# A change to a kernel

A Trainium2 kernel in Tile. Each change is traced through the code before it is run; then its result is given, and at the end why.

## The inputs

From the reference program:

~~~python
D_MODEL = 1024
BATCH = 1
SEQ = 1024
DEPTH = 2
EPS = 1e-6
ROPE_THETA = 10000.0
MASK_VALUE = -1e30
DN_HEADS = 4
DN_DK = 128
DN_DV = 128
DN_CONV = 4
DN_CHUNK = 64
SC_CHANNELS = 512
SC_CONV = 3
HG_HEADS = 4
HG_DK = 128
HG_DV = 128
HG_CHUNK = 64
SWA_PATTERNS = ((128, 1), (512, 4), (2048, 16))
SWA_HEADS = 4
SWA_DH = 128
FFN_HIDDEN = -(-8 * D_MODEL // (3 * 256)) * 256
DN_W = DN_HEADS * DN_DK
DN_VW = DN_HEADS * DN_DV
AB_SPLITS = (2 * DN_W + DN_VW, DN_VW, DN_HEADS, DN_HEADS, SC_CHANNELS, SC_CHANNELS, SC_CHANNELS)
AB_IN = sum(AB_SPLITS)
AB_OUT = DN_VW + SC_CHANNELS
HG_W = HG_HEADS * HG_DK
HG_VW = HG_HEADS * HG_DV
SWA_W = len(SWA_PATTERNS) * SWA_HEADS * SWA_DH
CD_SPLITS = (HG_W, HG_W, HG_VW, HG_VW, SWA_W, SWA_W, SWA_W)
CD_IN = sum(CD_SPLITS)
CD_OUT = HG_VW + SWA_HEADS * SWA_DH
N_EVEN = (DEPTH + 1) // 2
N_ODD = DEPTH // 2
kernel_name = 'hybrid_deltanet_shortconv_hgrn2_dilated_swa'
_drawn_inputs = setup_inputs
def setup_inputs(seed: int = 0) -> dict:
    key = jax.random.key(seed)
    keys = iter(jax.random.split(key, 24))
    f32 = jnp.float32
    def dense(shape, fan_in):
        return jax.random.normal(next(keys), shape, f32) * (fan_in ** -0.5)
    def gain(shape):
        return 1.0 + 0.02 * jax.random.normal(next(keys), shape, f32)
    x = jax.random.normal(next(keys), (BATCH, SEQ, D_MODEL), f32)
    norm_mix_g = gain((DEPTH, D_MODEL))
    norm_ffn_g = gain((DEPTH, D_MODEL))
    norm_final_g = gain((D_MODEL,))
    ab_w_in = dense((N_EVEN, D_MODEL, AB_IN), D_MODEL)
    dn_conv_w = dense((N_EVEN, DN_CONV, 2 * DN_W + DN_VW), DN_CONV)
    dn_a_log = jnp.log(jax.random.uniform(next(keys), (N_EVEN, DN_HEADS), f32, 1.0, 16.0))
    dt = jnp.exp(jax.random.uniform(next(keys), (N_EVEN, DN_HEADS), f32, math.log(1e-3), math.log(1e-1)))
    dn_dt_bias = dt + jnp.log(-jnp.expm1(-dt))
    dn_norm_g = gain((N_EVEN, DN_DV))
    sc_conv_w = dense((N_EVEN, SC_CONV, SC_CHANNELS), SC_CONV)
    ab_w_out = dense((N_EVEN, AB_OUT, D_MODEL), AB_OUT)
    cd_w_in = dense((N_ODD, D_MODEL, CD_IN), D_MODEL)
    hg_lower_bounds = 0.1 * jax.random.normal(next(keys), (N_ODD, HG_W), f32)
    hg_norm_g = gain((N_ODD, HG_DV))
    cd_w_out = dense((N_ODD, CD_OUT, D_MODEL), CD_OUT)
    ffn_w_gate = dense((DEPTH, D_MODEL, FFN_HIDDEN), D_MODEL)
    ffn_w_up = dense((DEPTH, D_MODEL, FFN_HIDDEN), D_MODEL)
    ffn_w_down = dense((DEPTH, FFN_HIDDEN, D_MODEL), FFN_HIDDEN)
    return {'x': x, 'norm_mix_g': norm_mix_g, 'norm_ffn_g': norm_ffn_g, 'norm_final_g': norm_final_g,
            'ab_w_in': ab_w_in, 'dn_conv_w': dn_conv_w, 'dn_a_log': dn_a_log, 'dn_dt_bias': dn_dt_bias,
            'dn_norm_g': dn_norm_g, 'sc_conv_w': sc_conv_w, 'ab_w_out': ab_w_out,
            'cd_w_in': cd_w_in, 'hg_lower_bounds': hg_lower_bounds, 'hg_norm_g': hg_norm_g,
            'cd_w_out': cd_w_out, 'ffn_w_gate': ffn_w_gate, 'ffn_w_up': ffn_w_up, 'ffn_w_down': ffn_w_down}
def setup_inputs(seed=0):
    import zlib
    import numpy as np
    out = dict(_drawn_inputs(seed))
    spreads = {}
    factors = {'norm_ffn_g': 3.262, 'norm_final_g': 2.998, 'dn_norm_g': 7.178, 'hg_norm_g': 8.0}
    for name, (base, spread) in spreads.items():
        noise = np.random.default_rng([zlib.crc32(name.encode()), seed]).standard_normal(out[name].shape)
        drawn = base * np.exp(spread * noise) if base else spread * noise
        out[name] = jnp.asarray(drawn.astype(out[name].dtype))
    for name, factor in factors.items():
        out[name] = (out[name] * factor).astype(out[name].dtype)
    return out
~~~

## The kernel

This version passes the check below. Parts that the changes do not touch are left out, as marked.

~~~python
from contextlib import ExitStack
import numpy as np
import concourse.bass as bass
import concourse.tile as tile
from concourse import mybir
from concourse._compat import with_exitstack
F32 = mybir.dt.float32
F32R = mybir.dt.float32r
I32 = mybir.dt.int32
AF = mybir.ActivationFunctionType
ALU = mybir.AluOpType
PSUM = bass.MemoryType.PSUM
DRAM = bass.MemoryType.DRAM
MULT, ADD, SUB, MAX, MIN = ALU.mult, ALU.add, ALU.subtract, ALU.max, ALU.min
# ... lines 15 to 40 left out
def hybrid_trunk_kernel(ctx: ExitStack, tc: tile.TileContext, x_t, w_all, w_down, w_ba, vecs, c_f, c_i, c_rope, out):
    nc = tc.nc
    V, S, G, T = nc.vector, nc.scalar, nc.gpsimd, nc.tensor
# ... lines 44 to 52 left out
    ring = ctx.enter_context(pool("ring", side="right"))
# ... lines 54 to 67 left out
    onec = const.tile([P, 8], F32, name="onec")
    V.memset(onec, 1.0)
# ... lines 70 to 80 left out
        return ring.tile([P, 2, DM], F32R, tag="w", name="w", bufs=4)
# ... lines 82 to 85 left out
            raw = ring.tile([P, DM], F32, tag="raw", name="raw", bufs=2)
# ... lines 87 to 108 left out
    class Trunk:
# ... lines 110 to 126 left out
        def piece(self, half, d, eng=None, cols=ALL, n=None):
# ... lines 128 to 139 left out
            else:
                (eng or G).tensor_tensor(a, a, q, op=ADD)
        def rms(self, half, cols=ALL, between=lambda: None):
# ... lines 143 to 155 left out
            G.tensor_tensor(r, v, mhalf[:, 0:n], op=ALU.pow)
# ... lines 157 to 188 left out
    class Up:
        early = False
        def __init__(self, layer, left):
# ... lines 192 to 197 left out
            self.x, self.y, self.z, self.u2, self.g1, self.c22 = {}, {}, {}, {}, {}, {}
# ... lines 199 to 202 left out
        def raw(self, kind, f, spare=False):
            t = self.left.tile([P, DM], F32, tag="spare", name="raw", bufs=1) if spare else \
                ring.tile([P, DM], F32, tag="raw", name="raw", bufs=2)
# ... lines 206 to 225 left out
        def sums(self, a, b):
            s = self.left.tile([P, DM], F32, tag="s", name="ws", bufs=1)
            G.tensor_tensor(s[:, HT:], b[:, :HT], b[:, HT:], op=ADD)
            G.tensor_tensor(s[:, :HT], s[:, HT:], a[:, :HT], op=SUB)
            return s
        def sums_late(self, a, b, s):
            G.tensor_tensor(b[:, :HT], a[:, :HT], b[:, :HT], op=SUB)
            G.tensor_tensor(a[:, HT:], a[:, HT:], s[:, :HT], op=SUB)
# ... lines 234 to 251 left out
        def snap(self, f):
            g = self.g1[f] = self.gate()
# ... lines 254 to 257 left out
        def gate11(self, f):
            S.activation(self.g1[f], self.g1[f], AF.Silu)
# ... lines 260 to 276 left out
        def add22(self, f):
            c = self.c22[f] = self.kept(f >= 3, "c22")
# ... lines 279 to 282 left out
        def end21(self, f, t4):
# ... lines 284 to 286 left out
            V.tensor_tensor(h, self.g1.pop(f), x, op=MULT)
            dma(self.hid[0, f], h)
            self.tiles[f] = [h]
        def end12(self, f, b22):
# ... lines 291 to 296 left out
            G.tensor_tensor(h, h, self.c22.pop(f), op=MULT)
# ... lines 298 to 406 left out
                return ring.tile([P, DM], F32, tag="raw", name="raw", bufs=2)
# ... lines 408 to 468 left out
        def turn(self, tr, row, b11, b21, hx, close, left, right):
# ... lines 470 to 477 left out
            u0, g0 = (ring.tile([P, DM], F32, tag="raw", name="raw", bufs=2) for _ in range(2))
# ... lines 479 to 491 left out
            sub(G, u0[:, :HT], g0[:, :HT], u0[:, :HT])
            sub(G, g0[:, HT:], g0[:, HT:], s[:, :HT])
# ... lines 494 to 513 left out
                    if c is lo:
                        between()
            def high(t, src, cs=(lo, hi)):
                for c in cs:
                    S.copy(t[0][:, c, :], src[:, c, :])
            def rest(t, src):
                for c in (lo, hi):
                    sub(V, t[1][:, c, :], src[:, c, :], t[0][:, c, :].bitcast(F32))
            tr.scale(1, row, pb, (0,))
            g = [self.snap(0)]
            low = self.prepared(0, u0, "s3", "a22")
            s = self.left.tile([P, DM], F32, tag="s", name="ws", bufs=1)
            sub(G, s[:, HT:], ga[:, HT:], sa[:, :HT])
            tr.scale(1, row, pb, (1, 2, 3))
            self.upper(a1)
            comb(t1, a0, a1, a0)
            low()
            u1 = self.raw("u", 1)
            tr.scale(1, row, pb, range(KH, KT))
            low = self.prepared(0, g0, None, "s4")
            low()
            u2 = self.raw("u", 2)
            sub(G, u1[:, :HT], ga[:, :HT], u1[:, :HT])
            rest(t1, a0)
            self.p5(0, t1, psm())
            self.p5(1, t1, psm())
            g.append(self.snap(1))
            comb(t2, a0, b1, a0)
            rest(t2, a0)
            self.add11(0, g[0])
            g.append(self.snap(2))
            high(b22, b1)
            V.tensor_tensor(sa[:, HT:], u2[:, :HT], u2[:, HT:], op=ADD)
            sub(V, sa[:, :HT], sa[:, HT:], w2[:, :HT])
            low = self.prepared(2, sa, "s2", "s1")
            sub(G, w2[:, HT:], w2[:, HT:], sa[:, :HT])
            sub(G, u2[:, :HT], w2[:, :HT], u2[:, :HT])
            self.p6(0, t2)
            comb(t3, a1, b1, a1, low)
            self.p6(1, t2)
            rest(t3, a1)
            self.p5(2, t1, psg())
            low = self.prepared(1, u1, "s3", "a22")
            comb(t4, b0, b0, a0, low)
            self.p6(2, t2)
            rest(t4, b0)
            rest(b22, b1)
            close()
            self.right = right("up")
            self.ends((ga, sa, s), u2, w2, g, t3, t4, b22)
            return b22, t3, t4
        def upper(self, b12):
            pass
        def ends(self, one, u2, w2, g, t3, t4, b22):
            s1 = one[2]
            us = [self.take()]
            self.first = [self.hidden()]
            self.p7(0, t3)
            self.add22(0)
            us.append(self.take())
            self.right.tile([P, 32], F32, name="pad")
            self.p7(1, t3)
            self.add22(1)
            self.add11(1, g[1])
            self.gate11(0)
            self.gate11(1)
            low = self.prepared(1, s1, None, "s4", us[0])
            low()
            low = self.prepared(2, u2, "s3", "a22", us[1])
            low()
            self.add11(2, g[2])
            self.part(2, w2, None, "s4")
            a, b = self.raw("g", 3), self.raw("u", 3)
            low = self.prepared(3, a, "a11", "a12")
            self.end(0, t4, b22)
            low()
            s = self.sums(a, b)
            self.w3 = a, b, s
            self.gate11(2)
            self.end(1, t4, b22)
# ... lines 594 to 601 stand in the diff
            self.qk = {f[1:]: dr.tile([2, P, 2, HT], F32, name=f"qk{i}") for i, f in enumerate(self.HEADS) if f[0] == "k"}
            self.bkq = {(h, half): dr.tile([3, P, HT], F32, name=f"bkq{h}{half}") for h in range(4) for half in range(2)}
            self.b12 = dr.tile([P, KH, HT], F32, name="b12")
            self.units = {f: {} for f in range(n)}
            self.x, self.y, self.z, self.u2, self.g1, self.c22 = {}, {}, {}, {}, {}, {}
            self.snaps = self.right = None
        def src(self, kind, f):
            f = self.HEADS[f]
            if f[0] == "k":
                return w_all[W_AT["cd", (16 if kind == "g" else 28) + f[1] * 4 + f[2]]]
            return w_all[W_AT["cd", (4 if kind == "g" else 0) + f[1]]]
        def upper(self, b12):
            dma(self.b12, b12)
        def bounds(self, hp):
            self.lb, self.omlb = hp.tile([P, 4], F32, name="lb"), hp.tile([P, 4], F32, name="omlb")
            es2 = hp.tile([P, 8], F32, name="lbe")
            e, s2 = es2[:, 0:4], es2[:, 4:8]
            raw = vec[:, R_LB:R_LB + 4]
            V.tensor_tensor(e, raw, raw, op=SUB)
            S.activation(e, e, AF.Exp)
            V.reciprocal(s2, e)
            V.tensor_tensor(e, e, s2, op=MULT)
            V.tensor_tensor(self.lb, e, e, op=SUB)
            V.tensor_scalar(self.omlb, self.lb, -1.0, 1.0, op0=MULT, op1=ADD)
        def turned(self):
            return self.right.tile([P, HT], F32, tag="r", name="r", bufs=2)
        def done(self, f, i, half, c, psum=False):
            kind = self.HEADS[f]
            if kind[0] == "k":
                return self.roped(self.qk[kind[1:]][i, :, half], kind[1], half, c, psum)
            if i == 0:
                return self.forget(self.bkq[kind[1], half], kind[1], c)
            return self.query(self.bkq[kind[1], half], c, psum)
        def roped(self, dst, p, half, c, psum):
            t = slice(half * HT, (half + 1) * HT)
            r = self.turned()
            S.copy(r[0:64], c[64:128])
            S.copy(r[64:128], c[0:64])
            G.tensor_tensor(r, r, self.rope[:, 1, t], op=MULT)
            V.tensor_tensor(c, c, self.rope[:, 0, t], op=MULT)
            yield
            if p == 0:
                d = r if psum else c
                V.tensor_tensor(d, c, r, op=ADD)
            else:
                n = (None, 4, 16)[p]
                d = self.scratch("d")
                V.tensor_tensor(d.rearrange("p (r i) -> p i r", r=n), c.rearrange("p (i r) -> p i r", r=n),
                                r.rearrange("p (i r) -> p i r", r=n), op=ADD)
            dma(dst, d)
# ... lines 652 to 660 stand in the diff
            G.tensor_tensor(d, r, c, op=MULT)
            yield
            S.activation(r, c, AF.Ln, scale=self.omlb[:, h:h + 1], bias=self.lb[:, h:h + 1])
            S.activation(d, d, AF.Copy, scale=self.omlb[:, h:h + 1])
            dma(dst[1], d)
            yield
            for j in range(4):
                t = slice(j * P, (j + 1) * P)
                V.tensor_tensor_scan(c[:, t], onec[:, 0:1].to_broadcast([P, P]), r[:, t], 0.0, op0=MULT, op1=ADD)
            dma(dst[0], c)
            yield
        def query(self, dst, c, psum):
            r = self.turned()
            S.activation(r, c, AF.Tanh, scale=0.5)
            yield
            d = r if psum else c
            V.scalar_tensor_tensor(d, r, 1.0, c, op0=ADD, op1=MULT)
            dma(dst[2], d)
            yield
        def add22(self, f):
            c = self.c22[f] = self.kept(f >= 2, "c22")
            S.copy(c, self.x[f])
            V.tensor_tensor(c, c, self.z[f], op=ADD)
        def row2(self, f, t4):
            x = self.x.pop(f)
            self.prod(x, f, "a22", t4, first=False)
            return self.done(f, 1, 0, x, True)
        def row1(self, f, b22):
            z = self.z.pop(f)
            self.prod(z, f, "s4", b22, first=False)
            del self.units[f]
            h = self.u2.pop(f)
            V.tensor_tensor(h, h, z, op=ADD)
            return self.done(f, 0, 1, h)
        def ends(self, one, u2, w2, g, t3, t4, b22):
            us = [self.take()]
            self.rope = self.right.tile([P, 2, T_LEN], F32, name="rope")
            dma(self.rope, c_rope)
            us.append(self.take())
            self.right.tile([P, 32], F32, name="pad")
            self.p7(0, t3)
            self.add22(0)
            self.p7(1, t3)
            self.add22(1)
            self.add11(1, g[1])
            low = self.prepared(1, one[2], None, "s4", us[0])
            low()
            g0 = self.done(0, 0, 0, self.g1.pop(0))
            next(g0)
            low = self.prepared(2, u2, "s3", "a22", us[1])
            low()
            self.add11(2, g[2])
            next(g0)
            self.part(2, w2, None, "s4")
            a, b = self.raw("g", 3), self.raw("u", 3)
            low = self.prepared(3, a, "a11", "a12")
            g1 = self.done(1, 0, 0, self.g1.pop(1))
            next(g1)
            x0 = self.row2(0, t4)
            low()
            next(g1)
            next(x0)
            s = self.sums(a, b)
            self.w3 = a, b, s
            z0 = self.row1(0, b22)
            next(x0)
            next(z0)
            c0 = self.done(0, 1, 1, self.c22.pop(0))
            x1 = self.row2(1, t4)
            next(z0)
            next(c0)
            next(x1)
# ... lines 733 to 739 stand in the diff
                b22, t3, t4 = self.turn(tr, row, b11, b21, hx, close, left, right)
            t1, t2 = self.t12
            n, self.tail = len(self.HEADS), iter(())
            with tc.manual_schedule(engines={E.PE, E.DVE, E.Activation, E.Pool, E.SP}):
                self.p7(2, t3)
                for f in range(3, n):
                    self.pair(f, n, b11, b21, b22, t1, t2, t3, t4)
            return [[b11, b21], [t1, b22]]
        def pair(self, f, count, b11, b21, b22, t1, t2, t3, t4):
            n = f + 1
            more = n < count
            self.p1(f, b11)
            self.add22(f - 1)
            c = self.done(f - 1, 1, 1, self.c22.pop(f - 1))
            if f == 3:
                a, b, s = self.w3
                self.sums_late(a, b, s)
                self.part_b(3, s)
            else:
                self.part_d(f, self.a)
            if more:
                an = self.raw("g", n, n % 3 == 1) if f == 3 else self.next
                if f > 3:
                    bn = self.raw("u", n, n % 3 == 2)
            else:
                low = [self.left.tile([P, DM], F32, tag=t, name="raw", bufs=1) for t in ("spare", "s")]
                for i, raw in enumerate(low):
                    dma(raw.rearrange("p (k t) -> p k t", k=2), self.b12[:, 2 * i:2 * i + 2])
                raws = [ring.tile([P, DM], F32, tag="raw", name="raw", bufs=2) for _ in range(2)]
                for i, raw in enumerate(raws):
                    dma(raw, w_all[W_AT["cd", 8 + i]])
            next(c)
            self.p2(f, b21, psm())
            g = self.snap(f)
            next(self.tail, None)
            if f == 3:
                bn = self.raw("u", n)
                self.part_c(3, b)
                self.part_d(3, a)
            next(c)
            self.add11(f, g)
            next(self.tail, None)
            if more:
                s = self.sums(an, bn)
            g = self.done(f, 0, 0, self.g1.pop(f))
            next(g)
            x = self.row2(f - 1, t4)
# ... lines 787 to 826 stand in the diff
            next(x)
            next(z)
            self.first = []
            for raw in raws:
                self.first.append(unit())
                split(self.first[-1][:, 0, :], self.first[-1][:, 1, :], raw)
            next(z)
            next(z, None)
    def down(layer, up, tr, hx, hr, src, step, after):
        NK = NF // 2
        places = iter("hhxxxx" "hhhhxx" "hhxxxx" "hhhhxx" "hhxxxx" "xxhhhh")
        x = [up.bank, psm(), psm(), psm()]
        z = [psg(), psg(), psu(), psu()]
        def weights(src, n):
            w = unit()
            raw = ring.tile([P, DM], F32, tag="raw", name="raw", bufs=2)
            dma(raw[:, 0:n], src)
            split(w[:, 0, 0:n], w[:, 1, 0:n], raw[:, 0:n])
            return w
        def operand(src, i):
            n = min(2, NK - 2 * i)
            p, b = (hx, 6) if next(places) == "x" else (hnp, 8)
            q = p.tile([P, KH, HT], F32R, tag="hn", name="hidq", bufs=b)
            raw = hr.tile([P, 2, HT], F32, tag="hr", name="hr", bufs=2)
            dma(raw[:, 0:n], src[2 * i:2 * i + n].rearrange("f p t -> p f t"))
            split(q[:, 0:n, :], q[:, 2:2 + n, :], raw[:, 0:n])
            return q
        def add(half, d, o, cols=ALL, done=True):
            h = tr.at(half, d)[:, cols]
            with tc.high_priority(offset=100):
                V.tensor_tensor(h, h, o[:, cols], op=ADD)
            if done:
                after(half, d, cols)
        def last(part, d):
            a, b = slice(0, HT // 2), slice(HT // 2, HT)
            with tc.manual_schedule(engines={mybir.EngineType.PE}):
                oa, ob = psu(), psm()
                part(oa, range(NK), a)
                add(1, d, oa, a)
                part(ob, range(3), b)
                r = tr.rms(1, a)
                part(ob, range(3, 7), b)
                scaled(1, a, tr.spread(r))
                part(ob, range(7, NK), b)
                add(1, d, ob, b)
                scaled(1, b, tr.spread(tr.rms(1, b)))
        def s1_done(q):
            if layer == 1 and q == 3:
                add(1, q, z[q], done=False)
        def s3_done(q):
            add(1, q + 4, x[q], done=False)
            add(1, q + 4, z[q])
        wd, sd = w_down[layer], up.sums_d
        b1, b2 = slice(0, NK), slice(NK, NF)
        products = (
            (wd[0, 0], up.hid[0, b1], x, True, lambda q: add(0, q, x[q], done=False)),
            (wd[0, 1], up.hid[0, b2], z, True, lambda q: add(0, q, z[q])),
            (sd[3], up.ts[0], z, True, s1_done),
            (sd[0], up.ts[1], x, False, lambda q: add(1, q, x[q], done=False)),
            (sd[2], up.ts[2], x, False, s3_done),
            (wd[1, 1], up.ts[3], x, False, lambda q: add(0, q + 4, x[q])),
            (sd[1], up.hid[1, b2], z, False, lambda q: add(1, q, z[q])))
        ops = {0: up.lead}
        for n, (w_src, _, banks, new, then) in enumerate(products):
            ops[n + 1] = []
            ws = {} if n else dict(enumerate(up.lead_w))
            def at(t):
                if t // 8 not in ws:
                    m = min(DM, ND - t // 8 * DM)
                    ws[t // 8] = weights(w_src[:, t // 8 * DM:t // 8 * DM + m], m)
                return ws[t // 8], slice(t % 8 * P, (t % 8 + 1) * P)
            for q in range(4):
                def part(o, ks, cols=ALL, first=new):
                    for k in ks:
                        w, c = at(q * NK + k)
                        b = ops[n][k // 2]
                        mm3(o[:, cols], [(w[:, 0, c], w[:, 1, c], b[:, k % 2, cols], b[:, 2 + k % 2, cols])],
                            first and k == 0, k == NK - 1, skip_group_check=True)
                        t = q * NK + k
                        if t % 7 == 3 and t < 42 and n + 1 < len(products):
                            ops[n + 1].append(operand(products[n + 1][1], t // 7))
                if (layer, n, q) == (1, len(products) - 1, 3):
                    last(lambda o, ks, cols: part(o, ks, cols, True), q)
# ... lines 910 to 937 left out
    def mixer_ab(hn, rb, hp, tr, first, second, close):
# ... lines 939 to 952 left out
        def lead(o, half, carry=None):
            xp = fp.tile([P, 3 + HT], F32, tag="xp", name="xp", bufs=3)
            if half == 0:
                G.memset(xp[:, 0:3], 0.0)
            else:
                G.tensor_copy(xp[:, 0:3], carry)
# ... lines 959 to 978 left out
        with ExitStack() as es:
# ... lines 980 to 983 left out
            sc_names = ("beta", "g", "gc", "gl", "c1", "c2", "cu", "gt", "rk", "rq", "bk")
# ... lines 985 to 990 left out
            def scalars():
                with ExitStack() as e2:
# ... lines 993 to 1008 left out
                    V.tensor_scalar(t1, ba[:, :, 0:4], -80.0, None, op0=MAX)
# ... lines 1010 to 1013 left out
                    V.tensor_scalar(t2, t1, 0.0, None, op0=MAX)
# ... lines 1015 to 1029 left out
                    g2 = sca["g"].rearrange("p c h -> p (c h)")
                    T.matmul(o[:, 0:32], tri, g2, start=True, stop=True)
                    T.matmul(o[:, 32:64], ones, g2, start=True, stop=True)
# ... lines 1033 to 1044 left out
                    V.tensor_scalar(sca["c1"], sca["beta"], 0.5, None, op0=MULT)
# ... lines 1046 to 1057 left out
            def short_conv(tick):
# ... lines 1059 to 1063 left out
                for hh in range(2):
                    wb = wload(("abg", 2 * hh), ("abg", 2 * hh + 1))
                    for i in range(2):
# ... lines 1067 to 1069 left out
                        G.memset(cs[:, 0:2], 0.0)
# ... lines 1071 to 1094 left out
            if True:
# ... lines 1096 to 1098 left out
                def conv_silu(h, which, w, half, carry, d):
# ... lines 1100 to 1102 left out
                    if half == 0:
                        G.tensor_copy(carry[:, which, :], xp[:, HT:])
# ... lines 1105 to 1116 left out
                def chunk_mats(h, half, kk, v):
# ... lines 1118 to 1133 left out
                    G.tensor_tensor(r8, n8, mhalf[:, 0:8], op=ALU.pow)
# ... lines 1135 to 1200 left out
            def inverses():
# ... lines 1202 to 1216 left out
                with ExitStack() as e2:
# ... lines 1218 to 1231 left out
                    G.memset(y, 0.0)
                    G.memset(y.rearrange("p a b -> p (a b)")[:, 0:1024:33], 1.0)
# ... lines 1234 to 1246 left out
                    for i in range(2):
                        yts.append(xp_.tile([P, 4, P], F32, name=f"yt{i}"))
                        G.memset(yts[i], 0.0)
                        x64s.append(xp_.tile([64, 4, 64], F32, name=f"x64{i}"))
                        G.memset(x64s[i], 0.0)
# ... lines 1252 to 1255 left out
            def delta(yd, xd, load_al, load_cx):
# ... lines 1257 to 1264 left out
                def level1(c, lv):
# ... lines 1266 to 1271 left out
                    z1 = z1s[c] = bt("z1", [4, 32])
                    for r in (0, 64):
                        V.tensor_copy(z1[r:r + 32], lv[r:r + 32, 0:P].rearrange("p (h t) -> p h t", h=4))
                    for b in range(4):
                        G.tensor_copy(yt[b * 32:(b + 1) * 32, :, b * 32:(b + 1) * 32],
                                      yd[b * 32:(b + 1) * 32, e0:e0 + 4, :])
                    for b in range(2):
                        G.tensor_copy(x64[b * 32:(b + 1) * 32, :, b * 32:(b + 1) * 32],
                                      xd[b * 32:(b + 1) * 32, e0:e0 + 4, :])
                def level2(c, lv):
                    yt, x64, z1 = yts[c % 2], x64s[c % 2], z1s.pop(c)
                    for h in range(4):
                        for r in (0, 64):
                            T.matmul(lv[r:r + 32, 256 + h * 32:256 + (h + 1) * 32], xd[r:r + 32, c * 4 + h, :],
                                     z1[r:r + 32, h, :], start=True, stop=True)
# ... lines 1287 to 1302 left out
                def level4(c, lv):
# ... lines 1304 to 1313 left out
                    V.tensor_tensor(ys[c], yt, hb(sca["c1"][:, c, :]), op=MULT)
# ... lines 1315 to 1362 left out
                def gated(c):
# ... lines 1364 to 1370 left out
                    G.tensor_tensor(rr, ss, mhalf[:, 0:4], op=ALU.pow)
# ... lines 1372 to 1422 left out
    def mixer_cd(hn, hp, pairs):
# ... lines 1424 to 1428 left out
        with ExitStack() as es:
# ... lines 1430 to 1447 left out
            G.memset(attn, 0.0)
# ... lines 1449 to 1463 left out
            def hgrn(h, half, states):
                b, kk, q = raws.pop(2 * h + half)
                def decayed(bs):
# ... lines 1467 to 1478 left out
                    else:
                        S.activation(mb[:, :, 1, :], mb[:, :, 1, :], AF.Exp)
                        G.tensor_copy(mb[:, :, 0, :], kb[:, :, 0, :])
# ... lines 1482 to 1521 left out
                for r in range(4):
                    z = slice(r * 32, (r + 1) * 32)
                    G.tensor_copy(attn[z, :, z], ac[z])
# ... lines 1525 to 1581 left out
                G.tensor_tensor(rr, ss, mhalf[:, 0:4], op=ALU.pow)
# ... lines 1583 to 1646 left out
            class Attend:
# ... lines 1648 to 1674 left out
                def scores(self, n):
# ... lines 1676 to 1681 left out
                    for j, jj, m, z in self.blocks(n):
# ... lines 1683 to 1685 left out
                        S.activation(s[:, z], s[:, z], AF.Exp, scale=-1.0, bias=nm, accum_out=self.st[:, j, 1:2])
                def short_scores(self, n):
# ... lines 1688 to 1696 left out
                    for x in range(2):
# ... lines 1698 to 1700 left out
                        S.activation(s[:, z], s[:, z], AF.Exp, scale=-1.0, bias=nm,
# ... lines 1702 to 1845 left out
            for i in range(2):
                diag.append(tl(f"dp{i}", (256,)))
                G.memset(diag[i], 0.0)
# ... lines 1849 to 1872 left out
        S.activation(hi, x, AF.Copy, scale=g)
        V.scalar_tensor_tensor(lo, x, g, hi.bitcast(F32), op0=MULT, op1=SUB)
# ... lines 1875 to 1885 left out
        u, raw = unit(), ring.tile([P, DM], F32, tag="raw", name="raw", bufs=2)
# ... lines 1887 to 1908 left out
    ring.tile([P, 24], F32, name="pad")
# ... lines 1910 to 1928 left out
        S.activation(h, h, AF.Copy, scale=vec[:, R_FIN + d:R_FIN + d + 1])
# ... lines 1930 to 2055 left out
~~~

## The check

Each version is built for the chip and then run in the instruction-level simulator with its race detector on. The run must end, and the outputs must be finite and agree with the reference within bounds. A version can fail by a data race, a semaphore race, a deadlock, NaN or inf, wrong values, a read of memory that it has not written, or a refusal by the build. The simulator fills memory that was never written with NaN and refuses most reads of bytes that still belong to an earlier tile. Tile gives a tile its slot at its first write; tiles of one tag take their slots in the order in which the code first writes them, while other ready work may be reordered; a deadlock over slots is found when the kernel is built.

## Change 1, to the kernel above

~~~diff
--- before.py
+++ after.py
@@ -594,8 +594,8 @@
             self.block_load()
     class Pairs(Up):
         early = True
-        HEADS = (("k", 0, 0), ("k", 0, 1), ("k", 0, 2), ("k", 0, 3), ("f", 0), ("k", 1, 0), ("k", 1, 1), ("f", 1),
-                 ("k", 1, 2), ("k", 1, 3), ("f", 2), ("k", 2, 0), ("k", 2, 1), ("f", 3), ("k", 2, 2), ("k", 2, 3))
+        HEADS = (("k", 0, 0), ("k", 0, 1), ("k", 0, 2), ("k", 0, 3), ("k", 1, 0), ("k", 1, 1), ("f", 0), ("k", 1, 2),
+                 ("k", 1, 3), ("f", 1), ("k", 2, 0), ("k", 2, 1), ("f", 2), ("k", 2, 2), ("f", 3), ("k", 2, 3))
         def __init__(self, left):
             self.left, self.n = left, 0
             n = len(self.HEADS)
@@ -652,9 +652,9 @@
             yield
         def forget(self, dst, h, c):
             r = self.turned()
-            G.tensor_scalar(c, c, -44.0, None, op0=MAX)
+            V.tensor_scalar(c, c, -44.0, None, op0=MAX)
             S.activation(r, c, AF.Exp, scale=-1.0)
-            G.tensor_scalar(c, r, 1.0, None, op0=ADD)
+            S.activation(c, r, AF.Identity, bias=onec[:, 0:1])
             yield
             V.reciprocal(c, c)
             d = self.scratch("d")
@@ -733,7 +733,7 @@
             z1 = self.row1(1, b22)
             next(c0)
             next(x1)
-            self.spill = (z1, self.done(1, 1, 1, self.c22.pop(1)), self.done(2, 0, 0, self.g1.pop(2)))
+            self.spill = (self.done(1, 1, 1, self.c22.pop(1)), z1, self.done(2, 0, 0, self.g1.pop(2)))
         def run(self, tr, row, b11, b21, hx, close, left, right):
             E = mybir.EngineType
             with tc.manual_schedule(engines={E.PE, E.DVE, E.Activation, E.Pool}):
@@ -787,40 +787,42 @@
             next(x)
             if more:
                 self.part_a(n, an)
+            next(g)
             z = self.row1(f - 1, b22)
             next(x)
-            next(g)
             if more:
                 self.sums_late(an, bn, s)
             self.p6(f, t2)
             next(z)
+            next(g, None)
             self.p5(f, t1, psg())
             if more:
                 self.part_b(n, s)
-                if f == 3:
-                    z1, c1, g2 = self.spill
-                    for x in (z1, z, c1, z1, g2, c1):
-                        next(x)
-                    z = g2
-                next(g, None)
                 if n + 1 < count:
                     self.next = self.raw("g", n + 1, (n + 1) % 3 == 1)
+                next(z)
                 self.part_c(n, bn)
-                next(z)
                 next(g, None)
+                if f in (3, 4, 5):
+                    x = self.spill[f - 3]
+                    next(x)
+                    next(x)
                 self.tail = z
                 self.a = an
                 self.p7(f, t3)
                 return
             next(z)
+            next(g, None)
             for i, raw in enumerate(low):
                 raw = raw.rearrange("p (k t) -> p k t", k=2)
                 split(t1[0][:, 2 * i:2 * i + 2], t1[1][:, 2 * i:2 * i + 2], raw)
             self.p7(f, t3)
             self.add22(f)
+            next(z, None)
             c = self.done(f, 1, 1, self.c22.pop(f))
             next(c)
             x = self.row2(f, t4)
+            next(z, None)
             next(x)
             next(c)
             z = self.row1(f, b22)
~~~

### Trace

1. The hunks, in order.
- Hunk 1 reorders `HEADS`. The "f" entries move from indices 4, 7, 10, 13 to 6, 9, 12, 14. It touches `src`, `done` and the names of `self.qk`.
- Hunk 2, in `forget`, moves the clamp from G to V and turns the `+1.0` into an S `Identity` with `bias=onec[:, 0:1]`. It touches `c` and `r`.
- Hunk 3 swaps the first two entries of `self.spill`, giving (c1, z1, g2).
- Hunk 4, in `pair`, moves and adds `next` calls. The spill is drained one generator per trip at f = 3, 4, 5, and `z = g2` goes. It touches tag "r" (bufs=2), scratch "d", the `kept` tiles and the DRAM tiles `qk`, `bkq`.

2. `HEADS`. Counting gives 16 entries: all twelve ("k", p, j) and "f" 0 to 3. `src`, `self.qk` and `self.bkq` are keyed by the entry's content, so each entry still reads its own weights and writes its own DRAM tile. Indices 0 to 5 are "k", so the generators in `ends` and in the spill are all `roped`. The last entry is still ("k", 2, 3), and the one before it is now ("f", 3).

3. `forget` operands. `forget` is reached through `done(f, 0, 0, self.g1.pop(f))` and from `row1` with `h`, and G wrote `c` before, so `c` is SBUF. V `tensor_scalar` in place on SBUF fp32 is legal. `Identity` with scale 1 computes r + bias, and `V.memset(onec, 1.0)` writes `onec` at the start, shape [P, 8], sliced to [P, 1]. The Trainium skill, ScalarE: Activation LUTs, states that cheap functions such as identity sit in every table set and that a bias may be a per-partition pointer. The value is the same 1 + exp(-c), and exp(44) is finite in fp32.

4. Segments per generator. `roped` has 2 yields: step 1 writes `r`, step 2 reads `r` and issues `dma(dst, d)`. `query` has 2 yields. `forget` has 4: A writes `r`; B writes `d` and reads `r`; C rewrites `r` with `Ln` and stores `d`; D scans from `r` and stores `c`. A `next` without a default past the last yield would raise at trace time.

5. Counts on the `more` path. g receives `next(g)` before `row2`, the moved `next(g)`, then two `next(g, None)`: four in all, enough for `forget`, and the two without a default fit `roped`. x receives two. z receives `next(z)` after `p6`, `next(z)` before `part_c`, then two `next(self.tail, None)` in the following trip: four. The spill uses two `next` per `roped`: c1 at f = 3, z1 at f = 4, g2 at f = 5. `ends` had not stepped z1 in the printed lines; the old tuple stepped z1, c1 and g2 twice each, which agrees.

6. Counts at f = 15. g is `roped` and gets two plain and two defaulted calls. x = `row2(14)` is `query`, two calls. z = `row1(14)` is now `forget`: `next(z)` after `p6`, `next(z)` in the tail block, and two added `next(z, None)` make four. The later z = `row1(15)` is `roped`, with `next(z)` twice and one defaulted call. No store is dropped and nothing raises.

7. Does tag "r" ever need a third slot? Trip f = 6, where g is `forget` and z of 5 is `roped`:
- c step 1 takes a slot, c step 2 frees it.
- g A holds one slot; x step 1 holds the second; g B; x step 2 frees it.
- z step 1 takes it; g C; z step 2 frees it; g D frees the first.
The peak is 2.

8. Trip f = 7, where z = `row1(6)` is `forget` and c, x are `query`: g1 and x1 hold two slots, g2 and x2 free them, z A takes one, z B keeps it. In trip 8, c1 takes the second, tail C runs, c2 frees it, tail D frees z's slot, and then g1 starts. The peak is 2 again. The spill at f = 3, 4, 5 comes after z step 2 of a `roped`, with both slots free. At f = 15: z A, z B, z C, c1, z D, x1 in z's freed slot, c2. In trip 14 g is `forget` and z of 13 is `roped`, the pattern of trip 6. Tag "r" closes without a cycle.

9. Scratch "d". `forget` holds `d` from B to C. In trip 6, between g B and g C stand x step 2 of `row2(5)` and z step 1. HEADS[5] is ("k", 1, 1), p = 1, so x step 2 takes `self.scratch("d")` while g's `d` is live: two at once. The same holds in trips 9, 12 and 14. In the old order g B followed x step 2, with only z step 1 before g C. From z B to tail C the code runs g's exhausted `next`, the spill only for f ≤ 5, and c step 1, so one tile is live there. If `scratch` had one slot, the V add in x step 2 would need g C's store, which needs the `S.activation` on `d` that S issues after z step 1's copies; those need an "r" slot, held by g and by x until that same add. That is a cycle under `manual_schedule`. With two slots the step closes. The body of `scratch` is left out.

10. Delayed spill against held tiles. c1 holds `c22[1]`, from `self.kept(f >= 2, "c22")`, a separate place from later c22 tiles; it is now drained in trip 3 as before. z1 holds `h = self.u2.pop(1)` until the end of trip 4, and g2 holds `self.g1.pop(2)` until the end of trip 5. Meanwhile `snap(3)`, `snap(4)` and `snap(5)` call `self.gate()`. `turn` holds g[0], g[1], g[2] at once, and the old code held g1[2] with g1[3] through trip 3. With g1[2] pinned, trip 4 needs a tile for g1[4] while g1[3] was finished at g step 2 of trip 3; trip 5 likewise. If early gate tiles share a rotating tag, slots come from a free pool and two are live. For u2, `u2[1]` is pinned while `u2[2]` is freed in trip 3, `u2[3]` is live until `row1(3)` in trip 4, and `u2[4]` is written at `p6(4)` before z steps 1 and 2 free `u2[3]`: three live, as in old trip 3 with `u2[1]`, `u2[2]`, `u2[3]`. The bodies of `gate`, `kept` and `p6` are left out.

11. Values and order. The spilled inputs are SBUF tiles that nothing rewrites under their own names after `pop`; z1's product was added into `h` inside `row1(1)` in `ends`, so no PSUM bank is held. All three have p = 0 and `psum=False`, so `d = c` and no scratch is taken. Tile tracks the stores to `qk` and `bkq` against their readers in `mixer_cd`, which come after `run`. No manual semaphore is touched.

12. Weighing. Operands are legal, every generator reaches its store, and tag "r" peaks at 2 on each trip pattern. No fault follows from the printed lines. The riskiest new access is the second scratch "d" tile in x step 2 during g's B-to-C span; on the printed side the release of g's `d` is `dma(dst[1], d)` in segment C, and safety rests on the slot count of `scratch`. Next is the longer hold on g1[2]. Either would show as a deadlock at build. The forecast is a pass.

Verdict before the run: it passes the check (chance of passing: 62 in 100).

### Result

The version passed the check.

## Why change 1 passed

A near version deadlocked:

~~~text
DeadlockException: Deadlock detected!
Tile raw_12246 (needed by I-12247, InstDMACopy from kernel.py::87) is waiting for a slot of tag 'raw' (without tag= or offset=, a tile's tag is its name) of pool 'ring' (bufs=2); all of that tag's slots are held by raw_11653, raw_11654.
Tile r_11787 (needed by I-11788, InstTensorCopy from kernel.py::638) is waiting for a slot of tag 'r' (without tag= or offset=, a tile's tag is its name) of pool 'up' (bufs=2); all of that tag's slots are held by r_11728, r_11767.
[cut]
~~~

From that version to this one:

~~~diff
--- before.py
+++ after.py
@@ -819,12 +819,12 @@
             self.p7(f, t3)
             self.add22(f)
-            c, y = self.done(f, 1, 1, self.c22.pop(f)), z
+            next(z, None)
+            c = self.done(f, 1, 1, self.c22.pop(f))
             next(c)
             x = self.row2(f, t4)
-            next(y, None)
+            next(z, None)
             next(x)
             next(c)
             z = self.row1(f, b22)
-            next(y, None)
             next(x)
             next(z)
~~~

The tight place is tag "r" (`bufs=2` in `turned`) on the last trip, f = 15. With ("f", 3) at index 14, `z = self.row1(f - 1, b22)` is now a `forget`, which holds `r` until its scans; before, it was a `roped`, finished by two `next(z)`. The rule comes from the code and the message: a third `r` needs a slot freed by work that does not queue behind its writer.

The first added `next(z, None)`, before `next(c)`, lets the second run the scans before `next(x)`. Only c's tile is then live when x takes `r`.

The near version stepped `y` once before `next(x)` and once after `row1`. x's `S.copy(r[0:64], c[64:128])`, likely I-11788 on r_11787, waited while r_11728 and r_11767, likely z's and c's, held both slots. x's `V.tensor_tensor(c, c, self.rope[:, 0, t], op=MULT)` overwrites what those copies read, so it waits for them. The V add and V scans that free the slots are written after it inside `manual_schedule`, and the Trainium skill, PSUM — Partial Sum Buffer, states that the VectorE queue is strict FIFO. The wait of raw_12246 is likely downstream, since `raws` are split only later. Such a deadlock yields no program. A chip run of the passing version: not run.

The trace in hindsight. The forecast was right. Step 8 decided it with the order "z A, z B, z C, c1, z D, x1 in z's freed slot, c2"; step 6 counted the same four calls on z. Step 5 is false in one count: the old tuple `(z1, z, c1, z1, g2, c1)` stepped `g2` once, and its second step came from `next(z)` after `z = g2`; the total of two steps stands. Step 12 ranked scratch "d" and g1[2] as the main risks and left out tag "r" at f = 15, where the near version deadlocked. Step 9 rested on the left-out `scratch`, step 10 on the left-out `gate`, `kept` and `p6`, including the guesses that `kept` picks a separate place and that `p6` writes `u2`. The result settles that two overlapping "d" tiles and the longer holds on g1[2] and u2[1] close no slot cycle in this build.

To carry over. When a reorder puts a longer generator on a loop's special last trip, list the live tiles of each small tag at every `next` there. Under `manual_schedule`, check that the last reader of a held tile is written before the instruction that needs its slot.
